# A change to a kernel

A Trainium2 kernel in Tile. Each change is traced through the code before it is run; then its result is given, and at the end why.

## The inputs

From the reference program:

~~~python
D_MODEL = 1024
BATCH = 1
SEQ = 1024
DEPTH = 2
N_A_LAYERS = DEPTH // 2
N_B_LAYERS = DEPTH - N_A_LAYERS
GDN_HEADS = 8
GDN_DK = 128
GDN_DV = 128
GDN_KDIM = GDN_HEADS * GDN_DK
GDN_VDIM = GDN_HEADS * GDN_DV
QKV_DIM = 2 * GDN_KDIM + GDN_VDIM
GDN_PROJ_DIM = QKV_DIM + GDN_VDIM + 2 * GDN_HEADS
CONV_WIDTH = 4
CHUNK = 64
SB_HEADS = 8
SB_DH = D_MODEL // SB_HEADS
SB_DIM = SB_HEADS * SB_DH
Q_BLOCK = 128
D_FF = -(-8 * D_MODEL // (3 * 256)) * 256
EPS = 1e-6
kernel_name = "yoco_gated_deltanet_stick_breaking"
_drawn_inputs = setup_inputs
def setup_inputs(seed: int = 0) -> dict:
    key = jax.random.key(seed)
    ks = jax.random.split(key, 17)
    f32 = jnp.float32
    def dense(k, shape, fan_in, scale=1.0):
        return jax.random.normal(k, shape, f32) * (scale * fan_in ** -0.5)
    def gain(k, shape):
        return 1.0 + 0.02 * jax.random.normal(k, shape, f32)
    out_scale = (2 * DEPTH) ** -0.5
    x = jax.random.normal(ks[0], (BATCH, SEQ, D_MODEL), f32)
    attn_norm = gain(ks[1], (DEPTH, D_MODEL))
    ffn_norm = gain(ks[2], (DEPTH, D_MODEL))
    gdn_w_in = dense(ks[3], (N_A_LAYERS, D_MODEL, GDN_PROJ_DIM), D_MODEL)
    gdn_conv_w = jax.random.normal(ks[4], (N_A_LAYERS, CONV_WIDTH, QKV_DIM), f32) * CONV_WIDTH ** -0.5
    gdn_a_log = jnp.log(jax.random.uniform(ks[5], (N_A_LAYERS, GDN_HEADS), f32, 1.0, 16.0))
    dt = jnp.exp(jax.random.uniform(ks[6], (N_A_LAYERS, GDN_HEADS), f32,
                                    math.log(1e-3), math.log(1e-1)))
    gdn_dt_bias = dt + jnp.log(-jnp.expm1(-dt))
    gdn_o_gain = gain(ks[7], (N_A_LAYERS, GDN_DV))
    gdn_w_out = dense(ks[8], (N_A_LAYERS, GDN_VDIM, D_MODEL), GDN_VDIM, out_scale)
    kv_norm = gain(ks[9], (D_MODEL,))
    w_kv = dense(ks[10], (D_MODEL, 2 * SB_DIM), D_MODEL)
    k_gain = gain(ks[11], (SB_DH,))
    sb_w_q = dense(ks[12], (N_B_LAYERS, D_MODEL, SB_DIM), D_MODEL)
    sb_q_gain = gain(ks[13], (N_B_LAYERS, SB_DH))
    sb_w_out = dense(ks[14], (N_B_LAYERS, SB_DIM, D_MODEL), SB_DIM, out_scale)
    ffn_w_gu = dense(ks[15], (DEPTH, D_MODEL, 2 * D_FF), D_MODEL)
    ffn_w_down = dense(ks[16], (DEPTH, D_FF, D_MODEL), D_FF, out_scale)
    return {"x": x, "attn_norm": attn_norm, "ffn_norm": ffn_norm,
            "gdn_w_in": gdn_w_in, "gdn_conv_w": gdn_conv_w, "gdn_a_log": gdn_a_log,
            "gdn_dt_bias": gdn_dt_bias, "gdn_o_gain": gdn_o_gain, "gdn_w_out": gdn_w_out,
            "kv_norm": kv_norm, "w_kv": w_kv, "k_gain": k_gain,
            "sb_w_q": sb_w_q, "sb_q_gain": sb_q_gain, "sb_w_out": sb_w_out,
            "ffn_w_gu": ffn_w_gu, "ffn_w_down": ffn_w_down}
def setup_inputs(seed=0):
    import zlib
    import numpy as np
    out = dict(_drawn_inputs(seed))
    spreads = {}
    factors = {'attn_norm': 5.203,
     'ffn_norm': 4.965,
     'gdn_o_gain': 8.0,
     'kv_norm': 23.269,
     'k_gain': 22.451,
     'sb_q_gain': 22.782}
    for name, (base, spread) in spreads.items():
        noise = np.random.default_rng([zlib.crc32(name.encode()), seed]).standard_normal(out[name].shape)
        drawn = base * np.exp(spread * noise) if base else spread * noise
        out[name] = __import__('jax').numpy.asarray(drawn.astype(out[name].dtype))
    for name, factor in factors.items():
        out[name] = (out[name] * factor).astype(out[name].dtype)
    return out
~~~

## The kernel

This version passes the check below. Parts that the changes do not touch are left out, as marked.

~~~python
from contextlib import ExitStack
import concourse.bass as bass
import concourse.tile as tile
from concourse import mybir
from concourse.masks import make_identity
from concourse._compat import with_exitstack
F32 = mybir.dt.float32
F32R = mybir.dt.float32r
U8 = mybir.dt.uint8
AF = mybir.ActivationFunctionType
ALU = mybir.AluOpType
AX = mybir.AxisListType
PSUM = bass.MemoryType.PSUM
DRAM = bass.MemoryType.DRAM
P = 128
EPS = 1e-6
@with_exitstack
def yoco_kernel(
    ctx: ExitStack,
    tc: tile.TileContext,
    x: bass.AP,
    attn_norm: bass.AP,
# ... lines 23 to 35 left out
    ffn_w_gu: bass.AP,
    ffn_w_down: bass.AP,
    out: bass.AP,
):
    nc = tc.nc
    act, dve, pool, pe, sp = nc.scalar, nc.vector, nc.gpsimd, nc.tensor, nc.sync
    x2, out2 = x[0], out[0]
    S, D = x2.shape
    NT = S // P
    KT = D // P
    H = gdn_a_log.shape[1]
    CW = gdn_conv_w.shape[1]
    NU = gdn_conv_w.shape[2] // P
    FF = ffn_w_down.shape[1]
    NF = FF // P
    HB = S // 2
    NTH = NT // 2
    DK = P
    def pool_(name, bufs=1, space=None):
        kw = {} if space is None else {"space": space}
        return ctx.enter_context(tc.tile_pool(name=name, bufs=bufs, **kw))
    cpool = pool_("cpool")
# ... lines 58 to 61 left out
    def u_tile():
        return pu.tile([P, HB], F32, tag="u", name="ups")
    def i_tile(shape=(P, 4, P)):
        return pi.tile(list(shape), F32, tag="i", name="ips")
    def n_tile(shape=(P, S)):
        return main.tile(list(shape), F32, tag="n", name="n", bufs=4)
    def x_tile(dt=F32R):
        return main.tile([P, HB], dt, tag="x", name="x", bufs=4 * KT)
    def bc(ap, n=P):
        return ap.unsqueeze(2).broadcast_to([ap.shape[0], ap.shape[1], n])
    ident = cpool.tile([P, P], F32, name="ident")
    make_identity(nc, ident)
    ones = cpool.tile([P, 1], F32, name="ones")
    pool.memset(ones, 1.0)
    mhalf = cpool.tile([P, 4], F32, name="mhalf")
# ... lines 77 to 94 left out
    convc = cpool.tile([P, NR1], F32, name="convc")
    gains = cpool.tile([P, NR2], F32, name="gains")
    dve.tensor_copy(convc, vps[:, 0, :NR1])
    dve.tensor_copy(gains, vps[:, 1, :NR2])
    def gain_cols(i, j, n):
        return gains[:, offs[i] + j * n : offs[i] + (j + 1) * n]
# ... lines 101 to 103 left out
    g_k = gain_cols(4, 0, 1)
    og_half = cpool.tile([P, 1], F32, name="og_half")
    dve.tensor_scalar(og_half, gain_cols(3, 0, 1), 0.5, None, op0=ALU.mult)
    g_q = cpool.tile([P, 1], F32, name="g_q")
    dve.tensor_scalar(g_q, gain_cols(5, 0, 1), float(P) ** -0.5, None, op0=ALU.mult)
    def split(raw, tag, bufs, shape=None, where=None):
        shape = list(raw.shape) if shape is None else shape
        where = main if where is None else where
        hi = where.tile(shape, F32R, tag=tag, name=tag + "h", bufs=bufs)
        lo = where.tile(shape, F32R, tag=tag, name=tag + "l", bufs=bufs)
        act.copy(hi, raw)
        dve.tensor_tensor(lo, raw, hi, op=ALU.subtract)
        return hi, lo
    def raw_tile(shape):
        return main.tile(shape, F32, tag="raw", name="raw", bufs=2)
    def col_unit(w2, c0, gain=None):
        raw = raw_tile([P, KT, P])
        sp.dma_start(raw, w2[:, c0 : c0 + P].rearrange("(kt p) c -> p kt c", p=P))
        if gain is not None:
            pool.tensor_tensor(raw, raw, bc(gain), op=ALU.mult)
        return split(raw, "w", 4)
    def row_unit(w2, r, tag, bufs, where):
        raw = raw_tile([P, D])
        sp.dma_start(raw, w2[r * P : (r + 1) * P, :])
        return split(raw, tag, bufs, where=where)
    def proj_steps(xT, w, take, m=P):
        wh, wl = w
        for hf in range(2):
            o = u_tile()[:m]
            for kt in range(KT):
                xh, xl = xT[hf][kt]
                pe.matmul(o, wh[:, kt, :m], xh, start=kt == 0, stop=False)
                pe.matmul(o, wh[:, kt, :m], xl, start=False, stop=False)
                pe.matmul(o, wl[:, kt, :m], xh, start=False, stop=kt == KT - 1)
                yield 642
            take(hf, slice(hf * HB, (hf + 1) * HB), o)
    class Lookahead:
        def __init__(self, units, load):
            self.todo, self.load, self.ready = list(units), load, []
            self.fill(2)
        def fill(self, n):
            while len(self.ready) < n and self.todo:
                self.ready.append(self.load(self.todo.pop(0)))
        def get(self):
            w = self.ready.pop(0)
            self.fill(1)
            return w
    def run(gen):
        for _ in gen:
            pass
    def proj(*args, **kw):
        run(proj_steps(*args, **kw))
    def merge(*streams):
        streams = [[g, max(total, 1), 0] for g, total in streams]
        while streams:
            st = min(streams, key=lambda v: v[2] / v[1])
            try:
                st[2] += next(st[0])
            except StopIteration:
                streams.remove(st)
    class Norm:
        def __init__(self, gain):
            self.gain, self.xT, self.hn = gain, [], []
        def tile(self, ht):
            n = n_tile()
            ss = main.tile([P, 1], F32, tag="nss", name="nss", bufs=4)
            act.activation(n, ht, AF.Square, accum_out=ss)
            pool.tensor_scalar(ss, ss, 1.0 / D, EPS, op0=ALU.mult, op1=ALU.add)
            pool.tensor_tensor(ss, ss, mhalf[:, 0:1], op=ALU.pow)
            dve.tensor_scalar(n, ht, ss, None, op0=ALU.mult)
            self.hn.append(n)
            if len(self.hn) == NTH:
                self.half()
        def half(self):
            part = []
            for kt in range(KT):
                ps = i_tile()
                for j in range(NTH):
                    pe.transpose(ps[:, j, :], self.hn[j][:, kt * P : (kt + 1) * P], ident)
                xh, xl = x_tile(), x_tile()
                psf = ps.rearrange("p a b -> p (a b)")
                if self.gain is None:
                    act.copy(xh, psf)
                    dve.tensor_tensor(xl, psf, xh, op=ALU.subtract)
                else:
                    g = self.gain[:, kt : kt + 1]
                    act.activation(xh, psf, AF.Copy, scale=g)
                    dve.scalar_tensor_tensor(xl, psf, g, xh, op0=ALU.mult, op1=ALU.subtract)
                part.append((xh, xl))
            self.xT.append(part)
            self.hn = []
# ... lines 195 to 210 left out
    def load_rows(src):
        acc = []
        for t in range(NT):
            acc.append([x_tile(F32) for _ in range(2)])
            for nh in range(2):
                sp.dma_start(acc[t][nh], src[t * P : (t + 1) * P, nh * HB : (nh + 1) * HB])
        return acc
    def out_group(oT, w2, heads, put):
        hid, ws = [], []
        for hd in heads:
            raw = raw_tile([P, S])
            sp.dma_start(raw, oT[hd])
            parts = []
            for hf in range(2):
                src = raw[:, hf * HB : (hf + 1) * HB]
                ah, al = x_tile(), x_tile()
                act.copy(ah, src)
                dve.tensor_tensor(al, src, ah, op=ALU.subtract)
                parts.append((ah, al))
            hid.append(parts)
            ws.append(row_unit(w2, hd, "w", 4, main))
        return down_steps(hid, ws, put)
    def add_into(acc):
        def put(t, nh, ps):
            dve.tensor_tensor(acc[t][nh], acc[t][nh], ps, op=ALU.add)
        return put
    def h_tiles(hp):
        return [hp.tile([P, D], F32, tag="h", name="h", bufs=NT) for _ in range(NT)]
    def final_put(acc, h, done):
        def put(t, nh, ps):
            ns = slice(nh * HB, (nh + 1) * HB)
            dve.tensor_tensor(h[t][:, ns], acc[t][nh] if acc is not None else h[t][:, ns], ps, op=ALU.add)
            if nh == 1:
                done(t, h[t])
        return put
    def ffn(h, xT, w_gu, w_down, hp, done):
        f = 0
        while f < NF:
            n = 3 if (NF - f) % 3 == 0 or NF - f > 4 else 2
            hid = []
            for i in range(f, f + n):
                sg = n_tile()
                parts = []
                def gate(hf, sl, ps):
                    act.activation(sg[:, sl], ps, AF.Silu)
                def up(hf, sl, ps):
                    s = sg[:, sl]
                    dve.tensor_tensor(s, s, ps, op=ALU.mult)
                    ah = hp.tile([P, HB], F32R, tag="hid", name="hidh", bufs=18)
                    al = hp.tile([P, HB], F32R, tag="hid", name="hidl", bufs=18)
                    act.copy(ah, s)
                    dve.tensor_tensor(al, s, ah, op=ALU.subtract)
                    parts.append((ah, al))
# ... lines 264 to 269 left out
    with tc.tile_pool(name="xin", bufs=1) as xp:
        norm = Norm(g_attn[0])
        for t in range(NT):
            ht = xp.tile([P, D], F32, tag="h", name="h", bufs=NT)
            sp.dma_start(ht, x2[t * P : (t + 1) * P, :])
            norm.tile(ht)
        xT = norm.xT
    oT0 = dpool.tile([H, P, S], F32, name="oT0")
    gcd = dpool.tile([H, S], F32, name="gcd")
    with tc.tile_pool(name="gdn", bufs=1) as gp:
        def block_mask(b, lo, hi, cols):
            mf = n_tile((P, P))
            pool.memset(mf, 0.0)
            v = mf.rearrange("p (j r) -> p j r", r=2 * b)[:, :, cols]
            n = v.shape[2]
            pool.memset(v, 1.0)
            pool.affine_select(out=v, in_=v, pattern=[[-2 * b, P // (2 * b)], [0, n]], base=-lo,
                               channel_multiplier=1, compare_op=ALU.is_ge, fill=0.0)
            pool.affine_select(out=v, in_=v, pattern=[[2 * b, P // (2 * b)], [0, n]], base=hi,
                               channel_multiplier=-1, compare_op=ALU.is_ge, fill=0.0)
            return mf
        def low_mask(b):
            m8 = gp.tile([P, P], U8, name=f"mlow{b}")
            dve.tensor_copy(m8, block_mask(b, b, 2 * b - 1, slice(0, b)))
            return m8
        def up_mask(b):
            m8 = gp.tile([P, P], U8, name=f"mup{b}")
            dve.tensor_copy(m8, block_mask(b, 0, b - 1, slice(b, 2 * b)))
            return m8
        BB = 16
        NB = P // BB
        mdiag = gp.tile([P, NB, BB], F32, name="mdiag")
        dve.tensor_copy(mdiag.rearrange("p a b -> p (a b)"), block_mask(BB // 2, 0, BB - 1, slice(0, BB)))
        eye = gp.tile([P, BB], F32, name="eye")
# ... lines 304 to 307 left out
        pool.affine_select(out=e127, in_=e127, pattern=[[0, P]], base=-(P - 1), channel_multiplier=1,
                           compare_op=ALU.is_ge, fill=0.0)
# ... lines 310 to 317 left out
        al8 = gp.tile([64, 2], F32, name="al8")
# ... lines 319 to 326 left out
        rows = n_tile((64, S))
        pool.memset(rows, 0.0)
        sp1 = n_tile((64, S))
        def gates(hf, sl, ps):
            act.activation(rows[0:H, sl], ps[0:H], AF.Tanh, scale=0.5)
            act.activation(sp1[A8, sl], ps[A8], AF.Identity, bias=al8[A8, 1:2])
        proj(xT, ab_w, gates, m=64)
# ... lines 334 to 336 left out
        act.activation(sp2, sp2, AF.Exp, scale=-1.0)
# ... lines 338 to 340 left out
        dve.tensor_tensor_scan(rows[A8], cmask[A8], sp1[A8], 0.0, op0=ALU.mult, op1=ALU.add)
# ... lines 342 to 348 left out
        def col_tile(nm):
            return gp.tile([P, NT, H], F32, name=nm)
# ... lines 351 to 361 left out
        def conv_take(u):
            xr = n_tile((P, S + CW - 1))
            y = gp.tile([P, S], F32, tag="y", name="y", bufs=7)
            w = [convc[:, j * NU + u : j * NU + u + 1] for j in range(CW)]
            def take(hf, sl, ps):
                if hf == 0:
                    pool.memset(xr[:, 0 : CW - 1], 0.0)
                act.copy(xr[:, CW - 1 + sl.start : CW - 1 + sl.stop], ps)
                ys = y[:, sl]
                dve.tensor_scalar(ys, xr[:, sl], w[0], None, op0=ALU.mult)
                for j in range(1, CW):
                    dve.scalar_tensor_tensor(ys, xr[:, j + sl.start : j + sl.stop], w[j], ys, op0=ALU.mult, op1=ALU.add)
                th = half("tmp", 3).rearrange("p a b -> p (a b)")
                act.activation(th, ys, AF.Tanh, scale=0.5)
                dve.scalar_tensor_tensor(ys, th, 1.0, ys, op0=ALU.add, op1=ALU.mult)
            return y, take
        def z_take():
            sz = [half("sz", 3).rearrange("p a b -> p (a b)") for _ in range(2)]
            def take(hf, sl, ps):
                act.activation(sz[hf], ps, AF.Tanh, scale=0.5)
                dve.scalar_tensor_tensor(sz[hf], sz[hf], 1.0, ps, op0=ALU.add, op1=ALU.mult)
            return sz, take
        def half(tag, bufs=2):
            return gp.tile([P, 4, P], F32, tag=tag, name=tag, bufs=bufs)
        def small(tag, bufs=4):
            return gp.tile([P, 4], F32, tag=tag, name=tag, bufs=bufs)
        def transpose4(src):
            ps = i_tile()
            for j in range(4):
                pe.transpose(ps[:, j, :], src(j), ident)
            return ps
        def mm4(lhs, rhs):
            ps = i_tile()
            for j in range(4):
                pe.matmul(ps[:, j, :], lhs[:, j, :], rhs[:, j, :], start=True, stop=True)
            return ps
        def mbc(m):
            return m.unsqueeze(1).broadcast_to([P, 4, P])
        ys, st = {}, {}
        def prep_steps(hd, hf):
            yk, yv, yq = (ys[hd, n] for n in "kvq")
            cs = slice(4 * hf, 4 * hf + 4)
            fs = slice(hf * HB, (hf + 1) * HB)
            def hv(t):
                return t[:, fs].rearrange("p (a b) -> p a b", b=P)
            k4, v4, q4 = hv(yk), hv(yv), hv(yq)
            gb = half("gb", 2)
            sp.dma_start(gb.rearrange("p a b -> p (a b)"), gcd[hd, fs].partition_broadcast(P))
            df = half("tmp", 3)
            dve.tensor_tensor(df, gb, bc(gcc[:, cs, hd]), op=ALU.subtract)
            a = half("a")
            pool.affine_select(out=a, in_=df, pattern=[[0, 4], [-1, P]], base=-1, channel_multiplier=1,
                               compare_op=ALU.is_ge, fill=30000.0)
            act.activation(a, a, AF.Exp, scale=-1.0)
            et = half("et")
            pool.affine_select(out=et, in_=df, pattern=[[0, 4], [1, P]], base=0, channel_multiplier=-1,
                               compare_op=ALU.is_ge, fill=-30000.0)
            act.activation(et, et, AF.Exp)
            act.activation(gb, gb, AF.Exp)
            yield 1
            kps = transpose4(lambda j: k4[:, j, :])
            sq = half("tmp", 3)
            act.activation(sq, kps, AF.Square)
            kd = half("kd")
            dve.tensor_tensor(kd, kps, bc(ekd[:, cs, hd]), op=ALU.mult)
            rk, r2, bp, bg = small("rk"), small("r2"), small("bp"), small("bg")
            dve.tensor_reduce(rk, sq, axis=AX.X, op=ALU.add)
            dve.tensor_scalar(rk, rk, 4.0 * EPS, None, op0=ALU.add)
            dve.reciprocal(r2, rk)
            dve.tensor_tensor(bp, r2, nb[:, cs, hd], op=ALU.mult)
            dve.tensor_tensor(bg, r2, nbeg[:, cs, hd], op=ALU.mult)
            pool.tensor_tensor(rk, rk, mhalf, op=ALU.pow)
            pool.tensor_tensor(rk, rk, hb[:, cs, hd], op=ALU.mult)
            yield 436
            gps = mm4(k4, k4)
            for j in range(4):
                dve.scalar_tensor_tensor(a[:, j, :], gps[:, j, :], bp[:, j : j + 1], a[:, j, :],
                                         op0=ALU.mult, op1=ALU.mult)
            yield 872
            am = half("tmp", 3)
            pool.tensor_tensor(am.rearrange("p a (b j) -> p a b j", j=BB), a.rearrange("p a (b j) -> p a b j", j=BB),
                               mdiag.unsqueeze(1).broadcast_to([P, 4, NB, BB]), op=ALU.mult)
            ad = gp.tile([P, 4, BB], F32, tag="ad", name="ad", bufs=2)
            dve.tensor_reduce(ad, am.rearrange("p a (b j) -> p a j b", j=BB), axis=AX.X, op=ALU.add)
            adv = dpool.tile([P, 4 * BB], F32, tag="adr", name="adr", bufs=2)
            sp.dma_start(adv, ad.rearrange("p a b -> p (a b)"))
            ab = gp.tile([P, BB, 4, BB], F32, tag="ab", name="ab", bufs=2)
            abf = ab.rearrange("p s c j -> p (s c j)")
            for b in range(NB):
                src = adv[b * BB : (b + 1) * BB, :].rearrange("s x -> (s x)")
                sp.dma_start(abf[b * BB : (b + 1) * BB, :], src.partition_broadcast(BB))
            aps = transpose4(lambda j: a[:, j, :])
            at = half("at")
            act.copy(at, aps)
            yield 436
            vps_ = transpose4(lambda j: v4[:, j, :])
            vb = half("vb")
            dve.tensor_tensor(vb, vps_, bc(rk), op=ALU.mult)
            yield 436
            kqps = mm4(k4, q4)
            dve.tensor_tensor(et, kqps, et, op=ALU.mult)
            yield 872
            qd = half("qd")
            pool.tensor_tensor(qd, q4, gb, op=ALU.mult)
            sq2 = half("tmp", 3)
            act.activation(sq2, q4, AF.Square)
            qps = i_tile((P, 4))
            for j in range(4):
                pe.matmul(qps[:, j : j + 1], sq2[:, j, :], ones, start=True, stop=True)
            qe = small("qe")
            dve.tensor_scalar(qe, qps, EPS * DK, 4.0 * EPS * EPS * DK, op0=ALU.mult, op1=ALU.add)
            yield 872
            t16 = gp.tile([P, 4, BB], F32, tag="tc", name="tc", bufs=2)
            pool.tensor_copy(t16, eye.unsqueeze(1).broadcast_to([P, 4, BB]))
            pr = gp.tile([P, 4, BB], F32, tag="pr", name="pr", bufs=2)
            for s_ in range(BB - 1, 0, -1):
                pool.tensor_tensor(pr[:, :, :s_], ab[:, s_, :, :s_], t16[:, :, s_ : s_ + 1].broadcast_to([P, 4, s_]),
                                   op=ALU.mult)
                pool.tensor_tensor(t16[:, :, :s_], t16[:, :, :s_], pr[:, :, :s_], op=ALU.add)
            tm = half("tm", 1)
            pool.tensor_tensor(tm.rearrange("p a (b j) -> p a b j", j=BB), t16.unsqueeze(2).broadcast_to([P, 4, NB, BB]),
                               mdiag.unsqueeze(1).broadcast_to([P, 4, NB, BB]), op=ALU.mult)
            st[hd, hf] = (k4, at, kd, vb, qd, et, bg, qe, tm)
            yield 1
        state = [None]
        def scan_steps(hd, hf):
            k4, at, kd, vb, qd, et, bg, qe, tm = st.pop((hd, hf))
            um = half("um")
            umf, tmf = um.rearrange("p a b -> p (a b)"), tm.rearrange("p a b -> p (a b)")
            dve.transpose(umf, tmf)
# ... lines 492 to 521 left out
            for j in range(4):
# ... lines 523 to 525 left out
                else:
                    rps = i_tile((P, P))
                    pe.matmul(rps, k4[:, j, :], state[0], start=True, stop=True)
                    r = gp.tile([P, P], F32, tag="r", name="r", bufs=2)
# ... lines 530 to 532 left out
                vnps = i_tile((P, P))
                pe.matmul(vnps, um[:, j, :], r, start=True, stop=True)
                vn = gp.tile([P, P], F32, tag="vn", name="vn", bufs=2)
                dve.tensor_copy(vn, vnps)
                yield 218
                if c < NT - 1:
                    sps = i_tile((P, P))
                    pe.matmul(sps, kd[:, j, :], vn, start=True, stop=True)
                    ns = gp.tile([P, P], F32, tag="st", name="st", bufs=2)
                    if state[0] is None:
                        dve.tensor_copy(ns, sps)
                    else:
                        dve.scalar_tensor_tensor(ns, state[0], egl[:, c, hd : hd + 1], sps, op0=ALU.mult, op1=ALU.add)
                pe.matmul(ops[:, j, :], et[:, j, :], vn, start=state[0] is None, stop=True)
                if c < NT - 1:
                    state[0] = ns
                yield 436
            ot = half("ot", 1)
            act.copy(ot, ops)
            sq3 = half("tmp", 3)
            act.activation(sq3, ops, AF.Square)
            ro = small("ro")
            dve.tensor_reduce(ro, sq3, axis=AX.X, op=ALU.add)
            dve.scalar_tensor_tensor(ro, ro, 1.0 / P, qe, op0=ALU.mult, op1=ALU.add)
            pool.tensor_tensor(ro, ro, mhalf, op=ALU.pow)
            dve.tensor_tensor(ot, ot, bc(ro), op=ALU.mult)
            yield 1
            otps = transpose4(lambda j: ot[:, j, :])
            og = half("og", 1)
            ogf = og.rearrange("p a b -> p (a b)")
            dve.scalar_tensor_tensor(ogf, otps.rearrange("p a b -> p (a b)"), og_half, ys[hd, "z"][hf],
                                     op0=ALU.mult, op1=ALU.mult)
            sp.dma_start(oT0[hd, :, hf * HB : (hf + 1) * HB], ogf)
            yield 436
        first = {"q": 0, "k": H, "v": 2 * H, "z": 3 * H}
        units = [(hd, n) for hd in range(H) for n in "kvqz"]
        la = Lookahead(units, lambda u: col_unit(wi, (first[u[1]] + u[0]) * P))
        def unit_steps(n):
            for _ in range(n):
                if not units:
                    return
                hd, nm = units[0]
                units.pop(0)
                w = la.get()
                ys[hd, nm], take = z_take() if nm == "z" else conv_take(first[nm] + hd)
                yield from proj_steps(xT, w, take)
        PREP, SCAN, UNIT = 3900, 9000, 10300
        run(unit_steps(3))
        merge((prep_steps(0, 0), PREP), (unit_steps(2), 2 * UNIT))
        items = [(hd, hf) for hd in range(H) for hf in range(2)]
        groups = [(0, 1), (2, 3), (4, 5), (6, 7)]
        acc = None
        for k, it in enumerate(items):
            streams = [(scan_steps(*it), SCAN)]
            if k + 1 < len(items):
                streams.append((prep_steps(*items[k + 1]), PREP))
            if units:
                streams.append((unit_steps(2), 2 * UNIT))
            else:
                acc = load_rows(x2) if acc is None else acc
                streams.append((out_group(oT0, gdn_w_out[0], groups.pop(0), add_into(acc)), 2 * UNIT))
            merge(*streams)
    def mixer_tail(groups, oT, w2, acc, hp, done):
        h = h_tiles(hp)
        for g in groups[:-1]:
            run(out_group(oT, w2, g, add_into(acc)))
        run(out_group(oT, w2, groups[-1], final_put(acc, h, done)))
        return h
    hsp = dpool.tile([S, D], F32, name="hsp")
    with tc.tile_pool(name="ffn0", bufs=1) as hp:
        norm = Norm(g_ffn[0])
        h = mixer_tail(groups, oT0, gdn_w_out[0], acc, hp, lambda t, ht: norm.tile(ht))
        norm1 = Norm(None)
        def spill(t, ht):
            sp.dma_start(hsp[t * P : (t + 1) * P, :], ht)
            norm1.tile(ht)
        ffn(h, norm.xT, ffn_w_gu[0], ffn_w_down[0], hp, spill)
        xT = norm1.xT
    oT1 = dpool.tile([H, P, S], F32, name="oT1")
    with tc.tile_pool(name="sba", bufs=1) as ap_:
        tc.keep_in_program_order(act.preload_act_table_set("natural_log_exp_and_others"))
        def sb_tile(tag, nm):
            return ap_.tile([P, S], F32R, tag=tag, name=nm, bufs=4 if tag != "v" else 3)
        def head_q(hd):
            hi, lo = sb_tile("q", "qh"), sb_tile("q", "ql")
            ss = ap_.tile([P, NT], F32, tag="ssq", name="ssq", bufs=2)
            def take(hf, sl, ps):
                act.activation(hi[:, sl], ps, AF.Copy, scale=g_q)
                dve.scalar_tensor_tensor(lo[:, sl], ps, g_q, hi[:, sl], op0=ALU.mult, op1=ALU.subtract)
                sq = ap_.tile([P, 4, P], F32, tag="sq", name="sq", bufs=2)
                act.activation(sq.rearrange("p a b -> p (a b)"), ps, AF.Square)
                sps = i_tile((P, 4))
                for j in range(4):
                    pe.matmul(sps[:, j : j + 1], sq[:, j, :], ones, start=True, stop=True)
                s_ = ss[:, 4 * hf : 4 * hf + 4]
                dve.tensor_scalar(s_, sps, 1.0 / P, EPS, op0=ALU.mult, op1=ALU.add)
                pool.tensor_tensor(s_, s_, mhalf, op=ALU.pow)
            qkv[hd, "q"] = (hi, lo, ss)
            yield from proj_steps(xT, la1.get(), take)
        def head_rows(hd, gain, tag):
            f = n_tile()
            hi, lo = sb_tile(tag, tag + "h"), sb_tile(tag, tag + "l")
            qkv[hd, tag] = (hi, lo)
            yield from proj_steps(xT, la1.get(), lambda hf, sl, ps: act.copy(f[:, sl], ps))
            for hf in range(2):
                hs = slice(hf * HB, (hf + 1) * HB)
                tps = i_tile()
                for j in range(4):
                    pe.transpose(tps[:, j, :], f[:, hf * HB + j * P : hf * HB + (j + 1) * P], ident)
                tpf = tps.rearrange("p a b -> p (a b)")
                if gain is None:
                    act.copy(hi[:, hs], tpf)
                    dve.tensor_tensor(lo[:, hs], tpf, hi[:, hs], op=ALU.subtract)
                    yield 436
                    continue
                sq = ap_.tile([P, 4, P], F32, tag="sq", name="sq", bufs=2)
                act.activation(sq, tps, AF.Square)
                ss = ap_.tile([P, 4], F32, tag="ss", name="ss", bufs=4)
                dve.tensor_reduce(ss, sq, axis=AX.X, op=ALU.add)
                pool.tensor_scalar(ss, ss, 1.0 / P, EPS, op0=ALU.mult, op1=ALU.add)
                pool.tensor_tensor(ss, ss, mhalf, op=ALU.pow)
                dve.tensor_tensor(sq, tps, bc(ss), op=ALU.mult)
                yield 436
                t2 = i_tile()
                for j in range(4):
                    pe.transpose(t2[:, j, :], sq[:, j, :], ident)
                t2f = t2.rearrange("p a b -> p (a b)")
                act.activation(hi[:, hs], t2f, AF.Copy, scale=gain)
                dve.scalar_tensor_tensor(lo[:, hs], t2f, gain, hi[:, hs], op0=ALU.mult, op1=ALU.subtract)
                yield 436
        def z_tile(tag):
            return ap_.tile([P, S], F32, tag=tag, name=tag, bufs=3)
        qkv, zs, ats, ofs = {}, {}, {}, {}
        def sb_weights(hd, tb):
            (qh, ql, qs), (kh, kl) = qkv[hd, "q"], qkv[hd, "k"]
            w = (tb + 1) * P
            ts_ = slice(tb * P, (tb + 1) * P)
            z = z_tile("z")
            for s0 in range(0, w, 512):
                n = min(512, w - s0)
                ss_ = slice(s0, s0 + n)
                zps = i_tile((P, 512))
                pe.matmul(zps[:, :n], qh[:, ts_], kh[:, ss_], start=True, stop=False)
                pe.matmul(zps[:, :n], qh[:, ts_], kl[:, ss_], start=False, stop=False)
                pe.matmul(zps[:, :n], ql[:, ts_], kh[:, ss_], start=False, stop=True)
                act.activation(z[:, ss_], zps[:, :n], AF.Copy, scale=qs[:, tb : tb + 1])
                yield 3 * max(107, n * 0.417)
            zd = z[:, ts_]
            pool.affine_select(out=zd, in_=zd, pattern=[[-1, P]], base=-1, channel_multiplier=1,
                               compare_op=ALU.is_ge, fill=-1e30)
            l = z_tile("l")
            act.activation(l[:, :w], z[:, :w], AF.Abs)
            act.activation(l[:, :w], l[:, :w], AF.Exp, scale=-1.0)
            act.activation(l[:, :w], l[:, :w], AF.Ln, bias=1.0)
            dve.scalar_tensor_tensor(l[:, :w], z[:, :w], 0.0, l[:, :w], op0=ALU.max, op1=ALU.add)
            rv = l[:, :w][:, ::-1]
            dve.tensor_tensor_scan(rv, rv, rv, 0.0, op0=ALU.add, op1=ALU.bypass)
            dve.tensor_tensor(z[:, :w], z[:, :w], l[:, :w], op=ALU.subtract)
            act.activation(z[:, :w], z[:, :w], AF.Exp)
            zs[hd, tb] = z
        def sb_transpose(hd, tb):
            pr, b = divmod(tb, 2)
            if b == 0:
                ats[hd, pr] = [ap_.tile([P, NT, 2 * P], F32R, tag="att", name="att" + n, bufs=3) for n in "hl"]
            ath, atl = ats[hd, pr]
            z = zs.pop((hd, tb))
            for j0 in range(0, tb + 1, 4):
                n = min(4, tb + 1 - j0)
                tps = i_tile()
                for j in range(n):
                    pe.transpose(tps[:, j, :], z[:, (j0 + j) * P : (j0 + j + 1) * P], ident)
                o = (slice(None), slice(j0, j0 + n), slice(b * P, (b + 1) * P))
                act.copy(ath[o], tps[:, :n, :])
                dve.tensor_tensor(atl[o], tps[:, :n, :], ath[o], op=ALU.subtract)
                yield 109 * n
        def sb_values(hd, pr):
            vh, vl = qkv[hd, "v"]
            ath, atl = ats.pop((hd, pr))
            if pr == 0:
                ofs[hd] = n_tile()
            of = ofs[hd]
            nj = 2 * pr + 2
            ops = i_tile((P, 2 * P))
            for j in range(nj):
                js = slice(j * P, (j + 1) * P)
                cs = slice(0, 2 * P) if j < nj - 1 else slice(P, 2 * P)
                pe.matmul(ops[:, cs], vh[:, js], ath[:, j, cs], start=j == 0, stop=False)
                pe.matmul(ops[:, cs], vh[:, js], atl[:, j, cs], start=False, stop=False)
                pe.matmul(ops[:, cs], vl[:, js], ath[:, j, cs], start=False, stop=j == nj - 1)
                yield 321
            act.copy(of[:, 2 * pr * P : (2 * pr + 2) * P], ops)
            if pr == NT // 2 - 1:
                sp.dma_start(oT1[hd], of)
        def sb_order():
            LAG = 2
            blocks = [(hd, tb) for hd in range(H) for tb in range(NT)]
            for k in range(len(blocks) + LAG):
                if k < len(blocks):
                    yield blocks[k], sb_weights(*blocks[k])
                if k >= LAG:
                    hd, tb = blocks[k - LAG]
                    yield blocks[min(k, len(blocks) - 1)], sb_transpose(hd, tb)
                    if tb % 2:
                        yield blocks[min(k, len(blocks) - 1)], sb_values(hd, tb // 2)
        order = list(sb_order())
        def sb_steps(hd):
            while order and order[0][0][0] == hd:
                yield from order.pop(0)[1]
        src = {"q": (sb_w_q[0], 0, g_attn[1]), "k": (w_kv, 0, g_kv), "v": (w_kv, H, g_kv)}
        units = [(hd, n) for hd in range(H) for n in "kqv"]
        la1 = Lookahead(units, lambda u: col_unit(src[u[1]][0], (src[u[1]][1] + u[0]) * P, src[u[1]][2]))
        def qkv_steps(hd):
            yield from head_rows(hd, g_k, "k")
            yield from head_q(hd)
            yield from head_rows(hd, None, "v")
        ATT, QKV = 20000, 35000
        run(qkv_steps(0))
        groups = [(0, 1), (2, 3), (4, 5), (6, 7)]
        for hd in range(H):
            if hd + 1 < H:
                merge((sb_steps(hd), ATT), (qkv_steps(hd + 1), QKV))
            else:
                acc = load_rows(hsp)
                def tail():
                    for g in groups[:2]:
                        yield from out_group(oT1, sb_w_out[0], g, add_into(acc))
                merge((sb_steps(hd), ATT), (tail(), 4 * UNIT))
        groups = groups[2:]
    with tc.tile_pool(name="ffn1", bufs=1) as hp:
        norm = Norm(g_ffn[1])
        h = mixer_tail(groups, oT1, sb_w_out[0], acc, hp, lambda t, ht: norm.tile(ht))
        ffn(h, norm.xT, ffn_w_gu[1], ffn_w_down[1], hp,
            lambda t, ht: sp.dma_start(out2[t * P : (t + 1) * P, :], ht))
_INS = ['x', 'attn_norm', 'ffn_norm', 'gdn_w_in', 'gdn_conv_w', 'gdn_a_log', 'gdn_dt_bias', 'gdn_o_gain',
        'gdn_w_out', 'kv_norm', 'w_kv', 'k_gain', 'sb_w_q', 'sb_q_gain', 'sb_w_out', 'ffn_w_gu', 'ffn_w_down']
_OUTS = [((1, 1024, 1024), 'float32')]
def kernel(**inputs):
    import numpy as _np
    import concourse.bacc as _bacc
    import concourse.tile as _tile
    from concourse import mybir as _mybir
    from concourse.bass_utils import run_bass_kernel_spmd as _run
    nc = _bacc.Bacc("TRN2", target_bir_lowering=False, num_devices=1)
    arrays, args = {}, []
    for name in _INS:
        a = _np.ascontiguousarray(inputs[name])
        arrays[f"in_{name}_dram"] = a
        args.append(nc.dram_tensor(f"in_{name}_dram", a.shape, _mybir.dt.from_np(a.dtype), kind="ExternalInput").ap())
    for i, (shape, dtype) in enumerate(_OUTS):
        dt = _mybir.dt.from_np(_np.dtype(dtype))
        args.append(nc.dram_tensor(f"out_{i}_dram", shape, dt, kind="ExternalOutput").ap())
# ... lines 784 to 789 left out
~~~

## The check

Each version is built for the chip and then run in the instruction-level simulator with its race detector on. The run must end, and the outputs must be finite and agree with the reference within bounds. A version can fail by a data race, a semaphore race, a deadlock, NaN or inf, wrong values, a read of memory that it has not written, or a refusal by the build. The simulator fills memory that was never written with NaN and refuses most reads of bytes that still belong to an earlier tile. Tile gives a tile its slot at its first write; tiles of one tag take their slots in the order in which the code first writes them, while other ready work may be reordered; a deadlock over slots is found when the kernel is built. The race detector takes semaphore waits and drains, with what follows from them, as order. Queue order serves between TensorE's matmuls and transposes, except in the row-tile case below; on another engine it does not order a compute instruction's write after an earlier compute instruction's read, whatever the distance. It also counts as data races, when nothing orders them, two engines on one PSUM bank and 32-partition quadrant, reads included; two matmuls from different row tiles of one tiling mode into one bank and quadrant; and two Pool instructions in which different Q7 cores both read or both write the same 16 partitions, the cores being counted from each operand's start partition. A wait on an engine's compute instruction covers its earlier compute instructions. Most reads of SBUF or PSUM bytes last written under another tensor's name are refused, padding included.

## Change 1, to the kernel above

~~~diff
--- before.py
+++ after.py
@@ -390,6 +390,10 @@
             for j in range(4):
                 pe.transpose(ps[:, j, :], src(j), ident)
             return ps
+        def row_squares(out_, ps):
+            for j in range(4):
+                junk = gp.tile([P, P], F32, tag="junk", name="junk", bufs=2)
+                act.activation(junk, ps[:, j, :], AF.Square, accum_out=out_[:, j : j + 1])
         def mm4(lhs, rhs):
             ps = i_tile()
             for j in range(4):
@@ -420,12 +424,10 @@
             act.activation(gb, gb, AF.Exp)
             yield 1
             kps = transpose4(lambda j: k4[:, j, :])
-            sq = half("tmp", 3)
-            act.activation(sq, kps, AF.Square)
             kd = half("kd")
             dve.tensor_tensor(kd, kps, bc(ekd[:, cs, hd]), op=ALU.mult)
             rk, r2, bp, bg = small("rk"), small("r2"), small("bp"), small("bg")
-            dve.tensor_reduce(rk, sq, axis=AX.X, op=ALU.add)
+            row_squares(rk, kps)
             dve.tensor_scalar(rk, rk, 4.0 * EPS, None, op0=ALU.add)
             dve.reciprocal(r2, rk)
             dve.tensor_tensor(bp, r2, nb[:, cs, hd], op=ALU.mult)
@@ -433,6 +435,7 @@
             pool.tensor_tensor(rk, rk, mhalf, op=ALU.pow)
             pool.tensor_tensor(rk, rk, hb[:, cs, hd], op=ALU.mult)
             yield 436
+            yield gated_out()
             gps = mm4(k4, k4)
             for j in range(4):
                 dve.scalar_tensor_tensor(a[:, j, :], gps[:, j, :], bp[:, j : j + 1], a[:, j, :],
@@ -463,14 +466,11 @@
             yield 872
             qd = half("qd")
             pool.tensor_tensor(qd, q4, gb, op=ALU.mult)
-            sq2 = half("tmp", 3)
-            act.activation(sq2, q4, AF.Square)
-            qps = i_tile((P, 4))
-            for j in range(4):
-                pe.matmul(qps[:, j : j + 1], sq2[:, j, :], ones, start=True, stop=True)
+            qps = transpose4(lambda j: q4[:, j, :])
             qe = small("qe")
-            dve.tensor_scalar(qe, qps, EPS * DK, 4.0 * EPS * EPS * DK, op0=ALU.mult, op1=ALU.add)
-            yield 872
+            row_squares(qe, qps)
+            dve.tensor_scalar(qe, qe, EPS * DK, 4.0 * EPS * EPS * DK, op0=ALU.mult, op1=ALU.add)
+            yield 436
             t16 = gp.tile([P, 4, BB], F32, tag="tc", name="tc", bufs=2)
             pool.tensor_copy(t16, eye.unsqueeze(1).broadcast_to([P, 4, BB]))
             pr = gp.tile([P, 4, BB], F32, tag="pr", name="pr", bufs=2)
@@ -549,21 +549,25 @@
                 yield 436
             ot = half("ot", 1)
             act.copy(ot, ops)
-            sq3 = half("tmp", 3)
-            act.activation(sq3, ops, AF.Square)
             ro = small("ro")
-            dve.tensor_reduce(ro, sq3, axis=AX.X, op=ALU.add)
+            row_squares(ro, ops)
             dve.scalar_tensor_tensor(ro, ro, 1.0 / P, qe, op0=ALU.mult, op1=ALU.add)
             pool.tensor_tensor(ro, ro, mhalf, op=ALU.pow)
             dve.tensor_tensor(ot, ot, bc(ro), op=ALU.mult)
+            pend.append((hd, hf, ot))
             yield 1
+        pend = []
+        def gated_out():
+            if not pend:
+                return 0
+            hd, hf, ot = pend.pop(0)
             otps = transpose4(lambda j: ot[:, j, :])
             og = half("og", 1)
             ogf = og.rearrange("p a b -> p (a b)")
             dve.scalar_tensor_tensor(ogf, otps.rearrange("p a b -> p (a b)"), og_half, ys[hd, "z"][hf],
                                      op0=ALU.mult, op1=ALU.mult)
             sp.dma_start(oT0[hd, :, hf * HB : (hf + 1) * HB], ogf)
-            yield 436
+            return 436
         first = {"q": 0, "k": H, "v": 2 * H, "z": 3 * H}
         units = [(hd, n) for hd in range(H) for n in "kvqz"]
         la = Lookahead(units, lambda u: col_unit(wi, (first[u[1]] + u[0]) * P))
@@ -592,6 +596,8 @@
                 acc = load_rows(x2) if acc is None else acc
                 streams.append((out_group(oT0, gdn_w_out[0], groups.pop(0), add_into(acc)), 2 * UNIT))
             merge(*streams)
+        while pend:
+            gated_out()
     def mixer_tail(groups, oT, w2, acc, hp, done):
         h = h_tiles(hp)
         for g in groups[:-1]:
@@ -613,61 +619,90 @@
         tc.keep_in_program_order(act.preload_act_table_set("natural_log_exp_and_others"))
         def sb_tile(tag, nm):
             return ap_.tile([P, S], F32R, tag=tag, name=nm, bufs=4 if tag != "v" else 3)
+        posts, clock = [], [0]
+        def post(delay, fn, *args):
+            posts.append((clock[0] + delay, fn, args))
+        def with_posts(gen):
+            for cost in gen:
+                clock[0] += cost
+                yield cost
+                while posts and posts[0][0] <= clock[0]:
+                    _, fn, args = posts.pop(0)
+                    yield fn(*args)
+        def flush():
+            while posts:
+                _, fn, args = posts.pop(0)
+                fn(*args)
+        def transpose_half(f, hf):
+            tps = i_tile()
+            for j in range(4):
+                pe.transpose(tps[:, j, :], f[:, hf * HB + j * P : hf * HB + (j + 1) * P], ident)
+            return tps
+        def row_norm(s_, tps):
+            sq = ap_.tile([P, 4, P], F32, tag="sq", name="sq", bufs=2)
+            act.activation(sq, tps, AF.Square)
+            dve.tensor_reduce(s_, sq, axis=AX.X, op=ALU.add)
+            pool.tensor_scalar(s_, s_, 1.0 / P, EPS, op0=ALU.mult, op1=ALU.add)
+            pool.tensor_tensor(s_, s_, mhalf, op=ALU.pow)
         def head_q(hd):
             hi, lo = sb_tile("q", "qh"), sb_tile("q", "ql")
             ss = ap_.tile([P, NT], F32, tag="ssq", name="ssq", bufs=2)
+            f = n_tile()
+            def norm(hf):
+                row_norm(ss[:, 4 * hf : 4 * hf + 4], transpose_half(f, hf))
+                return 436
             def take(hf, sl, ps):
+                act.copy(f[:, sl], ps)
                 act.activation(hi[:, sl], ps, AF.Copy, scale=g_q)
                 dve.scalar_tensor_tensor(lo[:, sl], ps, g_q, hi[:, sl], op0=ALU.mult, op1=ALU.subtract)
-                sq = ap_.tile([P, 4, P], F32, tag="sq", name="sq", bufs=2)
-                act.activation(sq.rearrange("p a b -> p (a b)"), ps, AF.Square)
-                sps = i_tile((P, 4))
-                for j in range(4):
-                    pe.matmul(sps[:, j : j + 1], sq[:, j, :], ones, start=True, stop=True)
-                s_ = ss[:, 4 * hf : 4 * hf + 4]
-                dve.tensor_scalar(s_, sps, 1.0 / P, EPS, op0=ALU.mult, op1=ALU.add)
-                pool.tensor_tensor(s_, s_, mhalf, op=ALU.pow)
+                post(3000, norm, hf)
             qkv[hd, "q"] = (hi, lo, ss)
             yield from proj_steps(xT, la1.get(), take)
-        def head_rows(hd, gain, tag):
+        def head_k(hd):
             f = n_tile()
-            hi, lo = sb_tile(tag, tag + "h"), sb_tile(tag, tag + "l")
-            qkv[hd, tag] = (hi, lo)
-            yield from proj_steps(xT, la1.get(), lambda hf, sl, ps: act.copy(f[:, sl], ps))
-            for hf in range(2):
+            hi, lo = sb_tile("k", "kh"), sb_tile("k", "kl")
+            qkv[hd, "k"] = (hi, lo)
+            def norm(hf):
+                tps = transpose_half(f, hf)
+                ss = ap_.tile([P, 4], F32, tag="ss", name="ss", bufs=4)
+                row_norm(ss, tps)
+                fs = f[:, hf * HB : (hf + 1) * HB].rearrange("p (a b) -> p a b", b=P)
+                dve.tensor_tensor(fs, tps, bc(ss), op=ALU.mult)
+                post(3000, back, hf)
+                return 436
+            def back(hf):
                 hs = slice(hf * HB, (hf + 1) * HB)
-                tps = i_tile()
-                for j in range(4):
-                    pe.transpose(tps[:, j, :], f[:, hf * HB + j * P : hf * HB + (j + 1) * P], ident)
-                tpf = tps.rearrange("p a b -> p (a b)")
-                if gain is None:
-                    act.copy(hi[:, hs], tpf)
-                    dve.tensor_tensor(lo[:, hs], tpf, hi[:, hs], op=ALU.subtract)
-                    yield 436
-                    continue
-                sq = ap_.tile([P, 4, P], F32, tag="sq", name="sq", bufs=2)
-                act.activation(sq, tps, AF.Square)
-                ss = ap_.tile([P, 4], F32, tag="ss", name="ss", bufs=4)
-                dve.tensor_reduce(ss, sq, axis=AX.X, op=ALU.add)
-                pool.tensor_scalar(ss, ss, 1.0 / P, EPS, op0=ALU.mult, op1=ALU.add)
-                pool.tensor_tensor(ss, ss, mhalf, op=ALU.pow)
-                dve.tensor_tensor(sq, tps, bc(ss), op=ALU.mult)
-                yield 436
-                t2 = i_tile()
-                for j in range(4):
-                    pe.transpose(t2[:, j, :], sq[:, j, :], ident)
-                t2f = t2.rearrange("p a b -> p (a b)")
-                act.activation(hi[:, hs], t2f, AF.Copy, scale=gain)
-                dve.scalar_tensor_tensor(lo[:, hs], t2f, gain, hi[:, hs], op0=ALU.mult, op1=ALU.subtract)
-                yield 436
+                tf = transpose_half(f, hf).rearrange("p a b -> p (a b)")
+                act.activation(hi[:, hs], tf, AF.Copy, scale=g_k)
+                dve.scalar_tensor_tensor(lo[:, hs], tf, g_k, hi[:, hs], op0=ALU.mult, op1=ALU.subtract)
+                return 436
+            def take(hf, sl, ps):
+                act.copy(f[:, sl], ps)
+                post(3000, norm, hf)
+            yield from proj_steps(xT, la1.get(), take)
+        def head_v(hd):
+            f = n_tile()
+            hi, lo = sb_tile("v", "vh"), sb_tile("v", "vl")
+            qkv[hd, "v"] = (hi, lo)
+            def rows(hf):
+                hs = slice(hf * HB, (hf + 1) * HB)
+                tf = transpose_half(f, hf).rearrange("p a b -> p (a b)")
+                act.copy(hi[:, hs], tf)
+                dve.tensor_tensor(lo[:, hs], tf, hi[:, hs], op=ALU.subtract)
+                return 436
+            def take(hf, sl, ps):
+                act.copy(f[:, sl], ps)
+                post(3000, rows, hf)
+            yield from proj_steps(xT, la1.get(), take)
         def z_tile(tag):
-            return ap_.tile([P, S], F32, tag=tag, name=tag, bufs=3)
+            return ap_.tile([P, S], F32, tag=tag, name=tag, bufs=3 if tag == "z" else 2)
         qkv, zs, ats, ofs = {}, {}, {}, {}
         def sb_weights(hd, tb):
             (qh, ql, qs), (kh, kl) = qkv[hd, "q"], qkv[hd, "k"]
             w = (tb + 1) * P
             ts_ = slice(tb * P, (tb + 1) * P)
-            z = z_tile("z")
+            z, l = z_tile("z"), z_tile("l")
+            sc = qs[:, tb : tb + 1]
             for s0 in range(0, w, 512):
                 n = min(512, w - s0)
                 ss_ = slice(s0, s0 + n)
@@ -675,16 +710,17 @@
                 pe.matmul(zps[:, :n], qh[:, ts_], kh[:, ss_], start=True, stop=False)
                 pe.matmul(zps[:, :n], qh[:, ts_], kl[:, ss_], start=False, stop=False)
                 pe.matmul(zps[:, :n], ql[:, ts_], kh[:, ss_], start=False, stop=True)
-                act.activation(z[:, ss_], zps[:, :n], AF.Copy, scale=qs[:, tb : tb + 1])
+                act.activation(l[:, ss_], zps[:, :n], AF.Abs, scale=sc)
+                dve.tensor_scalar(z[:, ss_], zps[:, :n], sc, None, op0=ALU.mult)
                 yield 3 * max(107, n * 0.417)
             zd = z[:, ts_]
             pool.affine_select(out=zd, in_=zd, pattern=[[-1, P]], base=-1, channel_multiplier=1,
                                compare_op=ALU.is_ge, fill=-1e30)
-            l = z_tile("l")
-            act.activation(l[:, :w], z[:, :w], AF.Abs)
             act.activation(l[:, :w], l[:, :w], AF.Exp, scale=-1.0)
             act.activation(l[:, :w], l[:, :w], AF.Ln, bias=1.0)
             dve.scalar_tensor_tensor(l[:, :w], z[:, :w], 0.0, l[:, :w], op0=ALU.max, op1=ALU.add)
+            pool.affine_select(out=l[:, ts_], in_=l[:, ts_], pattern=[[-1, P]], base=-1, channel_multiplier=1,
+                               compare_op=ALU.is_ge, fill=0.0)
             rv = l[:, :w][:, ::-1]
             dve.tensor_tensor_scan(rv, rv, rv, 0.0, op0=ALU.add, op1=ALU.bypass)
             dve.tensor_tensor(z[:, :w], z[:, :w], l[:, :w], op=ALU.subtract)
@@ -693,7 +729,7 @@
         def sb_transpose(hd, tb):
             pr, b = divmod(tb, 2)
             if b == 0:
-                ats[hd, pr] = [ap_.tile([P, NT, 2 * P], F32R, tag="att", name="att" + n, bufs=3) for n in "hl"]
+                ats[hd, pr] = [ap_.tile([P, NT, 2 * P], F32R, tag="att", name="att" + n, bufs=4) for n in "hl"]
             ath, atl = ats[hd, pr]
             z = zs.pop((hd, tb))
             for j0 in range(0, tb + 1, 4):
@@ -724,34 +760,39 @@
             if pr == NT // 2 - 1:
                 sp.dma_start(oT1[hd], of)
         def sb_order():
-            LAG = 2
             blocks = [(hd, tb) for hd in range(H) for tb in range(NT)]
-            for k in range(len(blocks) + LAG):
-                if k < len(blocks):
-                    yield blocks[k], sb_weights(*blocks[k])
-                if k >= LAG:
-                    hd, tb = blocks[k - LAG]
-                    yield blocks[min(k, len(blocks) - 1)], sb_transpose(hd, tb)
-                    if tb % 2:
-                        yield blocks[min(k, len(blocks) - 1)], sb_values(hd, tb // 2)
+            n = len(blocks)
+            for k in range(n + 3):
+                at_ = blocks[min(k, n - 1)][0]
+                if k < n:
+                    yield at_, sb_weights(*blocks[k])
+                if 2 <= k < n + 2:
+                    yield at_, sb_transpose(*blocks[k - 2])
+                if k >= 3 and blocks[k - 3][1] % 2:
+                    hd, tb = blocks[k - 3]
+                    yield at_, sb_values(hd, tb // 2)
         order = list(sb_order())
         def sb_steps(hd):
-            while order and order[0][0][0] == hd:
+            while order and order[0][0] == hd:
                 yield from order.pop(0)[1]
         src = {"q": (sb_w_q[0], 0, g_attn[1]), "k": (w_kv, 0, g_kv), "v": (w_kv, H, g_kv)}
         units = [(hd, n) for hd in range(H) for n in "kqv"]
         la1 = Lookahead(units, lambda u: col_unit(src[u[1]][0], (src[u[1]][1] + u[0]) * P, src[u[1]][2]))
         def qkv_steps(hd):
-            yield from head_rows(hd, g_k, "k")
+            yield from with_posts(head_all(hd))
+        def head_all(hd):
+            yield from head_k(hd)
             yield from head_q(hd)
-            yield from head_rows(hd, None, "v")
+            yield from head_v(hd)
         ATT, QKV = 20000, 35000
         run(qkv_steps(0))
+        flush()
         groups = [(0, 1), (2, 3), (4, 5), (6, 7)]
         for hd in range(H):
             if hd + 1 < H:
                 merge((sb_steps(hd), ATT), (qkv_steps(hd + 1), QKV))
             else:
+                flush()
                 acc = load_rows(hsp)
                 def tail():
                     for g in groups[:2]:
~~~

### Trace

1. Hunks in order.
 - (a) `row_squares`: four ACT Squares of PSUM columns into tag `junk` (2 × 512 B), sums by `accum_out`.
 - (b) `prep_steps`: `sq` and its reduce become `row_squares(rk, kps)`; `yield gated_out()` is added.
 - (c) `qps` becomes a transpose of `q4`, with row squares into `qe`.
 - (d) The end of `scan_steps` pushes `(hd, hf, ot)` on `pend`; `gated_out` does the gating, the store and tag `og` later, and `while pend` drains.
 - (e) `posts`, `clock`, `with_posts`, `flush`, `transpose_half`, `row_norm`; `head_q`, `head_k`, `head_v` defer their second parts by 3000.
 - (f) `z_tile`: `l` goes from 3 to 2. `sb_weights`: Abs from PSUM, z by DVE, a second mask on `l`.
 - (g) `att` goes from 3 to 4; `sb_values` lags one block more; `flush()` appears twice.

2. `row_squares`. `act.activation(junk, ps[:, j, :], AF.Square, accum_out=out_[:, j : j + 1])` reads fp32 PSUM and writes SBUF, legal for ScalarE. Trips j=0..3 fill columns 0..3 of `rk`, all written before `dve.tensor_scalar(rk, rk, ...)`. `kps` is also read by DVE for `kd`; two engines on one bank collide by the Trainium skill's PSUM page, but Tile's tracker serialises same-bank pairs of two engines. `junk` is never read, so its two slots simply recycle.

3. `qe`. Before: `sq2[:, j, :]` as stationary against `ones` gave, per time step, the sum over the 128 dims. Now `transpose4` puts time on partitions and the row sum runs over dims: the same [P,4]. The scale and bias are applied in place, same constants. Layout closes.

4. Names. `pend = []` and `def gated_out()` come after `prep_steps` is defined but before `run(unit_steps(3))` and the first merge, so both closures resolve. On the first call (prep of item 0) `pend` is empty and 0 is yielded, a legal cost.

5. Is `ot`, with one slot, overrun? In merge k, scan k pushes its `ot` at the end; prep k+1 calls `gated_out` at cost 437 of 3900, about 11%, popping item k-1. So for k=1..14, `ot` of k-1 is read in code before `act.copy(ot, ops)` of k. Merge 14 pops item 13.
 Merge 15 has no prep: `ot` 15 is first written in code while item 14 is pending, and its readers appear only in `while pend`. Does this lock? `ot` 15 needs the release of `ot` 14, hence the four transposes in `gated_out`, hence an `i` slot. The `i` tiles before that one in code are those of scan 15 (`ops` stays held) and whatever `down_steps` takes (left out); none of the printed ones needs `ot` 15 for its first write. `og` 14 needs only the store of item 13. Other ready work may pass the blocked copy, so the chain ends.
 The same shape exists in the `v` tag of the passing code: three slots, with head 1's `vl` needing `vh` of head 0, whose last reader `sb_values(0, 3)` is written in the next merge. That shows release by later code is handled, and the chain here has no return edge on the printed lines.

6. `sz`, three slots. z1 is the first unit of merge 1; its second half is written near 50% of the merge and needs `sz[0][0]`, read by `gated_out` of item 0 at 11% of merge 1. z2 in merge 3: the halves need items 1 and 2, gated in merges 2 and 3. z7 in merge 13 needs items 11 and 12, gated in merges 12 and 13. In order each time.

7. `oT0` readers. Units run out after merge 13 (5 + 27), so merges 14 and 15 load heads 0–1 and 2–3, stored long before. `mixer_tail` loads heads 4–7 after `while pend`, which stands inside the `gdn` pool. Closed.

8. Posts of one head: a projection costs 2·8·642 = 10272. K takes fall at 5136 and 10272, norms about 8136 and 13272, backs about 11136 and 16272. Q norms fall about 18400 and 23500; V `rows(0)` about 28800. The V take of hf=1 runs as the generator ends, so `rows(1)` is left in `posts`. All delays are equal, so the list stays sorted.

9. Who reads what `rows(1)` writes? Columns 512 and up of `vh`, `vl`: j ≥ 4, so `sb_values(hd, 2)` and later. Block tb=5 has its values at local k=8, which is labelled with the next head, in the following merge behind `sb_weights(hd+1, 0)` and `sb_transpose(hd, 6)`. Is `rows(1)` traced earlier? It falls at clock +3000 of 35000, about 9%, so sb cost about 1700 of 20000. Values(hd,2) starts after 321 + 763 = 1084.

10. Step 9 leaves a doubt, so trip by trip with fractions. Steps of `sb_steps(1)`: weights(1,0) yields 321 (0.016); transpose(0,6), tb=6, yields 436 and 327 (cost 1084, 0.054); then values(0,2), nj=6, yields 321 per j, tracing three matmuls before each yield. j=0 at entry cost 1084, j=4 at 2368 (0.118). The qkv stream reaches 0.118 at 4144. `rows(1)` fires once the clock passes 3000: after 5 yields of 642 = 3210 (0.092). The merge picks the smaller fraction. When sb resumes at 2368 it holds the smaller fraction, so qkv is at 0.118 or beyond, and `rows(1)` (run on the resume at 3210, 0.092) is already traced. The margin is narrow but fixed by Python, not by timing. For heads 0 and 6–7 the two `flush()` calls put it earlier still. No read precedes its write.

11. First-half consumers: `sb_weights(hd, 0)` needs the first K back and the first Q norm, both inside `qkv_steps(hd)`; `sb_values(hd, 0)` needs `rows(0)`. All sit before the next merge.

12. Slots in sba. `v`: as in step 5; the releaser `sb_values(hd, 3)` moves from k=9 to k=10, and it needs no `vl` of the next head. The two V transposes that wait hold two `i` slots, as before. `n`, four slots: f_k1, of0, f_q1, f_v1, then f_k2 takes f_k1's and f_q2 takes f_q1's; of1 takes f_v1's, free once `rows(1)` transposes. `att`: pr2 starts at k=6, values of pr0 were at k=4. `z`: block k needs k-3, transposed at k-1. `l` dies inside its block.

13. `norm` of K: `fs` overwrites the half of `f` after its transposes read it, a dependency Tile tracks; `back` transposes [time, dim] blocks back and scales by `g_k`. Same values as before.

14. `sb_weights`: Abs and `tensor_scalar` both read `zps`, serialised by bank. The scale is positive, |z| unmasked. Masked z = -1e30 gives max 0 plus a log term; the second `affine_select`, same pattern and base, sets `l` to 0 as before. Then exp(-1e30 - l) = 0. Finite.

15. Space in sba. Visible `main`: n 4·4128 = 16512, x 65536, raw 8192, w 16384, nss 128, in all 106752. sba: q 16384, k 16384, v 12288, ssq and ss 192, sq 4096, z 12288, l 8192, att 32768, in all 102592. Sum 209344 against about 212,800, leaving about 3,500 for `cpool`, of which about 1.2 KiB is visible; lines 77 to 94 are left out. In `gdn` only 1 KiB of `junk` is added, and the total cannot be formed.

16. Weighing. No certain fault was found. The riskiest new access is the V second half read by `sb_values(hd, 2)`, closed by `while posts and posts[0][0] <= clock[0]` with the fractions in step 10. Remaining risks: the `ot` slot at item 15 and the tight space. Forecast: the version passes.

Verdict before the run: it passes the check (chance of passing: 80 in 100).

### Result

The version passed the check.

## Why change 1 passed

A near version produced NaN or inf:

~~~text
NonfiniteError: oT0_310 has 65536 nan elements, 50%
~~~

From that version to this one:

~~~diff
--- before.py
+++ after.py
@@ -37,5 +37,4 @@
     ffn_w_down: bass.AP,
     out: bass.AP,
-    stop: int = 99,
 ):
     nc = tc.nc
@@ -598,5 +597,6 @@
                 streams.append((out_group(oT0, gdn_w_out[0], groups.pop(0), add_into(acc)), 2 * UNIT))
             merge(*streams)
-        gated_out()
+        while pend:
+            gated_out()
     def mixer_tail(groups, oT, w2, acc, hp, done):
         h = h_tiles(hp)
@@ -669,5 +669,5 @@
                 fs = f[:, hf * HB : (hf + 1) * HB].rearrange("p (a b) -> p a b", b=P)
                 dve.tensor_tensor(fs, tps, bc(ss), op=ALU.mult)
-                post(3500, back, hf)
+                post(3000, back, hf)
                 return 436
             def back(hf):
~~~

The place most easily broken is the tail of the deferred gating. `pend.append((hd, hf, ot))` ends each scan, and `yield gated_out()` in `prep_steps` pops at most one entry per prep (none in the preps of items 0 and 1). In merge k the prep of item k+1 pops item k-1, so merge 14 pops item 13. Merge 15 has no prep, because `if k + 1 < len(items)` is false. Items 14 and 15, the two halves of head 7, are therefore both in `pend` when the merges end.

`while pend:` stores both before `mixer_tail` reads `oT0`. The near version had a single `gated_out()`: it stored item 14 and left (7, 1) unwritten. The message fits: one head's `sp.dma_start(raw, oT[hd])` covers 128 × 1024 = 131072 elements, and 65536 NaN is exactly one 512-column half. The message names only `oT0`; that the half is (7, 1) follows from `pend.pop(0)`, which takes (7, 0) first. The deciding rule comes from the code (two entries against one call); that memory never written is filled with NaN is a rule of the check.

On a chip. No chip run of this version is shown, and a pass in the simulator leaves that open.

The trace in hindsight. The forecast was right. Steps 5 and 7 decided it: step 5 left items 14 and 15 pending at the last scan, and step 7 put `mixer_tail` after `while pend`. Step 16 ranked the V second half as riskier.

Step 10, "For heads 0 and 6–7 the two `flush()` calls": they cover heads 0 and 7 only. Head 6's `rows(1)` is traced in the merge of hd = 6, 3210 into `qkv_steps(7)`.

Steps 9 and 10 also compare the wrong pair, and "The margin is narrow" is false. The `rows(1)` of head hd (1 to 6) runs in merge hd, driven by `qkv_steps(hd + 1)`, while `sb_values(hd, 2)` is labelled hd + 1 and is traced in merge hd + 1. The `rows(1)` that fires beside `sb_values(0, 2)` in merge 1 is that of head 1. The order is thus fixed by the sequence of merges and not by the fractions on which step 16 relied.

Step 8, "backs about 11136 and 16272": the clock moves in 642s, so the norms run at 8346 and 13482, and the backs at 11556 and 16692; harmless.

The run settles the `ot` slot at item 15 and the space total, both of which rested on left-out lines (`down_steps`, `cpool`).

To carry over. When the second half of an item's work is moved into a queue drained by the next item's prologue, count the entries left after the last item, which has no successor, and check that the final drain empties them all before the first reader.
